# A change to a kernel

A Trainium2 kernel in raw Bass. Each change is traced through the code before it is run; then its result is given, and at the end why.

## The inputs

From the reference program:

~~~python
D_MODEL = 1024
BATCH = 1
SEQ = 1024
DEPTH = 1
EPS = 1e-6
POOL_WINDOWS = (2, 4, 8, 16)
POOL_GROUP = D_MODEL // 8
POOL_WIDTH = len(POOL_WINDOWS) * POOL_GROUP
DIL_PAIRS = ((128, 1), (512, 4), (2048, 16))
DIL_HEADS_PER_GROUP = 4
DIL_HEADS = len(DIL_PAIRS) * DIL_HEADS_PER_GROUP
DIL_HEAD_DIM = 64
DIL_QKV_WIDTH = DIL_HEADS * DIL_HEAD_DIM
DIL_OUT_WIDTH = DIL_HEADS_PER_GROUP * DIL_HEAD_DIM
REL_BUCKETS = 32
REL_MAX_DIST = 2048
SB_HEADS = 4
SB_HEAD_DIM = 128
SB_WIDTH = SB_HEADS * SB_HEAD_DIM
SB_BLOCK = 128
S5_WIDTH = D_MODEL // 2
S5_CH = 16
S5_GROUPS = S5_WIDTH // S5_CH
S5_STATE = 64
FFN_HIDDEN = ((8 * D_MODEL + 3 * 256 - 1) // (3 * 256)) * 256
N_BRANCHES = 4
IN_WIDTH = POOL_WIDTH + 3 * DIL_QKV_WIDTH + 3 * SB_WIDTH + S5_WIDTH
BRANCH_WIDTHS = (POOL_WIDTH, DIL_OUT_WIDTH, SB_WIDTH, S5_WIDTH)
BRANCH_WIDTH = sum(BRANCH_WIDTHS)
DN_HEAD_DIM = 128
DN_WIDTH = D_MODEL // 2
DN_HEADS = DN_WIDTH // DN_HEAD_DIM
SHORT_CONV = 4
GLA_VAL_DIM = 128
def setup_inputs(seed=0):
    out = dict(first_inputs(seed))
    for name, value in second_inputs(seed + 1).items():
        if name != "x":
            out[name + "_2"] = value
    return out
def setup_inputs(seed=0):
    import zlib
    import numpy as np
    out = dict(_drawn_inputs(seed))
    spreads = {}
    factors = {'pool_scale': 3.018,
     's5_a_re': 200.0,
     's5_a_im': 62.72,
     's5_log_dt': 64.0,
     's5_b_re': 64.0,
     's5_b_im': 64.0,
     's5_c_re': 64.0,
     's5_c_im': 64.0,
     'ffn_norm_g': 2.955}
    for name, (base, spread) in spreads.items():
        noise = np.random.default_rng([zlib.crc32(name.encode()), seed]).standard_normal(out[name].shape)
        drawn = base * np.exp(spread * noise) if base else spread * noise
        out[name] = jnp.asarray(drawn.astype(out[name].dtype))
    for name, factor in factors.items():
        out[name] = (out[name] * factor).astype(out[name].dtype)
    return out
~~~

## The kernel

This version passes the check below. Parts that the changes do not touch are left out, as marked.

~~~python
import math
import numpy as np
import concourse.bass as bass
from concourse import mybir
from concourse.alu_op_type import AluOpType as ALU
F32 = mybir.dt.float32
F32R = mybir.dt.float32r
I32 = mybir.dt.int32
ACT = mybir.ActivationFunctionType
AXX = mybir.AxisListType.X
T = 1024
NEG = -1.0e30
# ... lines 13 to 17 left out
DILS = (1, 4, 16)
HN_ = (0, 2, 1, 3)
# ... lines 20 to 34 left out
def shape_constants():
# ... lines 36 to 46 left out
    c["tpos"] = np.broadcast_to(np.arange(T, dtype=np.float32), (128, T))
    cnt = np.zeros((128, 4, 16), np.float32)
    for g, w in enumerate((2, 4, 8, 16)):
        cnt[:, g, :] = np.float32(1.0) / np.minimum(np.arange(16) + 1, w).astype(np.float32)
    c["cnt"] = cnt.reshape(128, 64)
    hot = np.zeros((32, 3, 384), np.float32)
    pen = np.full((128, 3, 384), NEG, np.float32)
    for g, d in enumerate(DILS):
        b = t5_buckets(d)
        for dist in range(129):
            hot[b[dist], g, dist + 127] = 1.0
            pen[:, g, dist + 127] = 0.0
    c["hot"] = np.concatenate([hot.reshape(32, 1152), np.zeros((96, 1152), np.float32)])
# ... lines 60 to 65 stand in the diff
EARLY_DIL = ((1, 2), (1, 4))
EARLY_SB = ((2, 2), (2, 4), (2, 3), (2, 0))
RESIDENT = ((3, 0), (2, 0))
RAW = EARLY_SB[0:3]
EARLY = EARLY_S5 + EARLY_DIL + EARLY_SB
PROJ = [("small", 28)]
for _hp in range(2):
# ... lines 73 to 79 left out
    def tiles(name, fts, kt, k0=0):
        for ft in fts:
            plan.append((name, ft, k0, kt))
    def merge(b, kt, beside=()):
        for ft in range(9):
# ... lines 85 to 95 left out
    tiles("w_in", range(34, 38), 8)
# ... lines 97 to 99 left out
    tiles("w_in", range(0, 4), 8)
    merge(0, 4)
    tiles("w_in", [4, 5], 8)
    for g in range(3):
        tiles("w_in", [10 + 2 * g, 11 + 2 * g, 16 + 2 * g, 17 + 2 * g] + ([6 + 2 * g, 7 + 2 * g] if g < 2 else []), 8)
# ... lines 105 to 107 left out
        tiles("w_in", [22 + h, 26 + h, 30 + h], 8)
# ... lines 109 to 112 left out
    k0 = 0
# ... lines 114 to 121 left out
    k0 = 0
# ... lines 123 to 141 left out
TB = 4 * T
# ... lines 143 to 199 left out
    def give(self, kind, *which):
        return self.count(kind, which, 1)
    def land(self, kind, *which):
        return self.count(kind, which, 16)
    def at(self, kind, which):
        return SEMAPHORE.get(kind, kind), self.value[kind, which] if self.written else 0
class Counted:
    def then_inc(self, *a):
        return self
# ... lines 209 to 212 left out
    def copy(self, *a, **k):
        return self
    def dma_start(self, *a, **k):
        return self
    def matmul(self, *a, **k):
        return self
# ... lines 219 to 228 left out
    def tensor_copy(self, *a, **k):
        return self
    def tensor_reduce(self, *a, **k):
        return self
    def tensor_scalar(self, *a, **k):
        return self
    def tensor_tensor(self, *a, **k):
        return self
    def tensor_tensor_scan(self, *a, **k):
        return self
    def transpose(self, *a, **k):
        return self
# ... lines 241 to 243 left out
    def wait_ge(self, kind, *which):
        if (kind, which) == (self.own, (0,)):
            return
        name, value = self.signals.at(kind, which)
        if value > self.past.get(name, 0):
            self.e.wait_ge(self.signals.sems[name], value)
            self.past[name] = value
    def step(self):
        self.n += 1
        return self.signals.give(self.own, self.n)
# ... lines 254 to 256 left out
    def next_product(self, name, ft, k0=0):
# ... lines 258 to 264 left out
    def take(self, pe, ring, name, *until):
        p = ring[0]
        ring.append(ring.pop(0))
        for x in self.read_by.get(p, ()):
            pe.wait_ge(*x)
        self.read_by[p] = until
        self.place[name] = p
        return self.aps[p]
    def of(self, name):
        return self.aps[self.place[name]]
def build(nc, A, out, scr, spill, bsc, hid):
    from contextlib import ExitStack
    ctx = ExitStack()
    with ctx:
        sig = Signals(lambda kind: ctx.enter_context(nc.semaphore(kind)))
        give, land = sig.give, sig.land
        named = [0]
        def mem(name, addr, shape, dt=F32):
            named[0] += 1
            h = nc.alloc_sbuf_tensor_at(f"{name}_{named[0]}", list(shape), dt, offset=addr)
            return h[tuple(slice(None) for _ in shape)]
# ... lines 286 to 290 left out
        psum = Pairs(pairs)
# ... lines 292 to 294 left out
        ident = mem("ident", base + 1728, [128, 128])
        mod = mem("mod", base + 2240, [128, 48])
        cond = mem("cond", base + 2432, [128, 8])
        comb = mem("comb", base + 2496, [128, 64])
# ... lines 299 to 309 left out
        heap = base0 + 16 * TB
        y_at = heap + 8 * TB
        work_at = heap + 16 * TB
        Y = [mem("yhi", y_at, [128, 4, T], F32R), mem("ylo", y_at + 4 * TB, [128, 4, T], F32R)]
        merged = mem("merged", heap, [128, 8, T])
# ... lines 315 to 319 left out
        def load_weights(sp, i):
# ... lines 321 to 327 left out
            sp.e.dma_start(raws[i % RING][:, 0:kt, :], A[name][ft, :, k0:k0 + kt, :]).then_inc(*land(f"w_raw{i % RING}", i))
        def weights_hi(act, i):
# ... lines 330 to 333 left out
            act.e.copy(whis[place(i)][:, ks, :], raws[i % RING][:, ks, :]).then_inc(*give("w_hi", i))
        def weights_lo(dve, i):
            ks = used_part(i)
            dve.wait_ge("w_hi", i)
            dve.e.tensor_tensor(wlos[place(i)][:, ks, :], raws[i % RING][:, ks, :],
                                whis[place(i)][:, ks, :].bitcast(F32), ALU.subtract).then_inc(*give("w_lo", i))
        def begin_sp(sp, name, ft, k0=0):
# ... lines 341 to 344 left out
        def begin_act(act, name, ft, k0=0):
# ... lines 346 to 349 left out
        def begin_dve(dve, name, ft, k0=0):
            i = dve.next_product(name, ft, k0)
            if 1 <= i and i + 2 < len(PLAN):
                weights_lo(dve, i + 2)
            return i
        dense = [0, 1, 2]
        half = [slice(0, 512), slice(512, 1024)]
# ... lines 357 to 359 left out
        def half_steps(pe, i, ps, xs, hf, order=None, done=True, signal=None):
# ... lines 361 to 370 left out
        def product_steps(pe, ring, name, ft, xs, *until, k0=0, order=None):
            i = pe.next_product(name, ft, k0)
            s, kt = i % RING, PLAN[i][3]
            assert kt == len(xs)
            ps = psum.take(pe, ring, i, *until)
            pe.wait_ge("w_lo", i)
            ins = None
            for at, k in enumerate(order or range(kt)):
                hi, lo, ready = xs[k]
                pe.wait_ge(*ready)
                for n, (w, x) in enumerate(((whis, hi), (whis, lo), (wlos, hi))):
                    for h in range(2):
                        ins = pe.e.matmul(ps[:, h * 512:(h + 1) * 512], w[s][:, k, :], x[:, h * 512:(h + 1) * 512],
                                          start=(at == 0 and n == 0), stop=(at == kt - 1 and n == 2))
                if at == kt - 1:
                    ins.then_inc(*give("prod", i))
                yield
        def product(*args, **kw):
            for _ in product_steps(*args, **kw):
                pass
# ... lines 391 to 406 left out
        def hi_of(act, dst, src, *signal):
            act.e.copy(dst, src).then_inc(*give(*signal))
        def lo_of(dve, dst, src, hi, *signal):
            dve.e.tensor_tensor(dst, src, hi.bitcast(F32), ALU.subtract).then_inc(*give(*signal))
# ... lines 411 to 418 left out
        X = mem("x", heap, [128, 8, T])
# ... lines 420 to 443 left out
        def input_pe(pe):
# ... lines 445 to 451 left out
            steps = [half_steps(pe, i, ps, XNH, 0, done=False) for i, ps in first]
# ... lines 453 to 530 left out
        XNH = [(XH[0][:, k, :], XH[1][:, k, :], (("xn_lo", k, 0), ("xn_lo", k, 1))) for k in range(8)]
        XN = [(hi, lo, ready[1]) for hi, lo, ready in XNH]
# ... lines 533 to 554 left out
            def tt(o, a, b, op):
                dve.wait_ge(*dve.last)
                dve.e.tensor_tensor(o, a, b, op).then_inc(*dve.step())
# ... lines 558 to 679 left out
        for hf in range(2):
            turned = [(f"ut{hf}{fl}{x}", 1) for fl in range(2) for x in range(2)]
# ... lines 682 to 696 left out
        def beside_pe(pe):
# ... lines 698 to 701 left out
            steps = stream()
# ... lines 703 to 901 left out
        def s5_dve(dve):
# ... lines 903 to 905 left out
            for hf in range(2):
# ... lines 907 to 919 left out
                dve.e.scalar_tensor_tensor(flat4(y), flat4(y), -1.0, flat4(cltmp), ALU.mult, ALU.subtract).then_inc(*give("s5_cl", hf))
            dve.wait_ge("s5_cl", 1)
            dve.wait_ge("bsc")
            for hf in range(2):
# ... lines 924 to 936 left out
                dve.e.tensor_tensor(wr, wr, wt, ALU.subtract).then_inc(*give("s5_w", hf, 0))
# ... lines 938 to 958 left out
                S, Cc, P, Q, R = work
# ... lines 960 to 966 left out
                dve.e.tensor_tensor(Q, P, Q, ALU.subtract).then_inc(*give("s5_turn", hf, 0))
# ... lines 968 to 971 left out
                dve.e.tensor_tensor(R, P, R, ALU.subtract).then_inc(*give("s5_turn", hf, 1))
# ... lines 973 to 978 left out
                dve.e.tensor_tensor(R, S, bi, ALU.mult).then_inc(*dve.step())
# ... lines 980 to 982 left out
                dve.e.tensor_tensor(R, S, br, ALU.mult).then_inc(*give("s5_rot", hf))
# ... lines 984 to 997 left out
                dve.e.tensor_tensor(H[0][:, :, 1:128], v8(P)[:, :, 0:127], v8(R)[:, :, 0:127], ALU.subtract).then_inc(*give("s5_h", hf, 0))
                dve.e.tensor_tensor(H[1][:, :, 1:128], v8(Q)[:, :, 0:127], v8(S)[:, :, 0:127], ALU.add).then_inc(*give("s5_h", hf, 1))
# ... lines 1000 to 1025 left out
        def cond_sp(sp, j0):
            adr, _ = COND[j0]
            def load(i):
# ... lines 1029 to 1031 left out
                sp.e.dma_start(adr[i % 3], A["w_ada"][k, :, j * T:(j + 1) * T]).then_inc(*land(f"adr{i % 3}", j0, i))
# ... lines 1033 to 1101 left out
        def merge_act(act, b, clear, branch=None, done=None):
            def gate(ft):
# ... lines 1104 to 1110 left out
                if ft - 2 >= (1 if b == 3 else 0):
                    act.wait_ge("merged", b, ft - 2)
# ... lines 1113 to 1125 left out
        def merge_dve(dve, b, branch=None, beside=iter(()), done=None):
# ... lines 1127 to 1131 left out
            for ft in range(8):
# ... lines 1133 to 1139 left out
                dve.wait_ge("prod", i)
                dve.wait_ge(f"gate_in{ft % 2}" if (b, ft) in EARLY and (b, ft) not in RESIDENT + RAW else "gate", b, ft)
                if b == 3:
                    dve.e.tensor_tensor(merged[:, ft, :], psum.of(i), g, ALU.mult).then_inc(*give("merged", b, ft))
                else:
                    dve.e.tensor_tensor(g, psum.of(i), g, ALU.mult).then_inc(*give("br", b, ft))
                    dve.wait_ge("br", b, ft)
# ... lines 1147 to 1152 stand in the diff
                if done:
                    done(dve, ft)
            for _ in beside:
                pass
        def merge_sp(sp, b, clear, branch=None, beside=iter(())):
            def gate(ft):
                if (b, ft) not in EARLY:
                    begin_sp(sp, "w_gate", b * 8 + ft)
                elif (b, ft) not in RESIDENT:
                    if ft - 2 >= (1 if b == 3 else 0):
                        sp.wait_ge("merged", b, ft - 2)
# ... lines 1164 to 1166 left out
                    sp.e.dma_start(gate_buffer(b, ft), spill[:, 18 + 8 * b + ft, :]).then_inc(*land(f"gate_in{ft % 2}", b, ft))
# ... lines 1168 to 1183 left out
        def early_act(act, gates, into, clear):
            for n, (b, ft) in enumerate(gates):
# ... lines 1186 to 1190 left out
                if (b, ft) in RAW:
                    act.e.copy(into, psum.of(i)).then_inc(*give("gate_raw", b, ft))
# ... lines 1193 to 1200 left out
        def early_sp(sp, gates, into):
            for b, ft in gates:
# ... lines 1203 to 1205 left out
                if (b, ft) not in RESIDENT:
                    sp.wait_ge("gate_raw" if (b, ft) in RAW else "gate", b, ft)
                    sp.e.dma_start(spill[:, 18 + 8 * b + ft, :], into).then_inc(*land("gate_out", b, ft))
# ... lines 1209 to 1221 left out
        def pool_sp(sp):
            sp.wait_ge("merged", 3, 7)
            sp.wait_ge("mod", 1)
            sp.e.dma_start(cnt, A["c_cnt"]).then_inc(*land("c_cnt"))
            sp.e.dma_start(pw, A["pool_w"]).then_inc(*land("c_pw"))
# ... lines 1227 to 1242 left out
        def pool_act(act):
            act.wait_ge("merged", 3, 7)
            act.wait_ge("mod", 1)
            for g in range(4):
# ... lines 1247 to 1250 left out
                act.e.copy(psets[g % 2][0][:, PADW:], psum.of(i)).then_inc(*give("pool_u", g))
# ... lines 1252 to 1259 left out
        def pool_dve(dve):
            dve.wait_ge("merged", 3, 7)
# ... lines 1262 to 1265 left out
            for g in range(4):
# ... lines 1267 to 1285 left out
                dve.e.tensor_tensor(dst[:, PADW:], dst[:, PADW:], u[:, PADW:], ALU.subtract).then_inc(*give("pool_m", g, 2))
                if g >= 1:
                    pool_mix_dve(dve, g - 1)
        def pool_mix_dve(dve, g):
            src = window_tiles(g)[3]
            dve.wait_ge("yp_hi", g)
            lo_of(dve, Y[1][:, g, :], src[:, PADW:], Y[0][:, g, :], "yp_lo", g)
        def pool_rest_sp(sp):
            sp.wait_ge("yp_lo", 3)
        blkm = mem("blk", y_at, [128, 128])
        dbias = mem("dbias", y_at + 512, [128, 4, 256])
        Qs = [mem("Qs", y_at + 4608 + n * 8192, [128, 2, T]) for n in range(2)]
        K2 = mem("K2", y_at + 20992, [128, 2, T])
        Vf = mem("Vf", y_at + 29184, [128, 2, T])
        dil_gate = tile("dgate", y_at + 29184)
        Vt = mem("Vt", y_at + 37376, [128, 8, 256])
# ... lines 1302 to 1314 stand in the diff
            nb = 8 // dil
            return [(v[blk // nb, (blk % nb) * 128:(blk % nb) * 128 + 128, :], o)]
        def dil_stored(eng, u):
            for x in range(2 if u >= 16 else 1):
                eng.wait_ge(f"dil_st{u % 4}{x}", u)
        def dil_sp(sp):
            sp.wait_ge("merged", 0, 7)
            sp.wait_ge("mod", 3)
            sp.e.dma_start(blkm, A["c_blk"]).then_inc(*land("c_blk"))
            def queries(g):
# ... lines 1325 to 1327 left out
                        yield
            for g in range(3):
                sp.wait_ge("bsc")
                if g:
                    sp.wait_ge("dil_sb", 8 * g - 1)
                for n, h in enumerate(HN_):
                    src = bass.AP(tensor=bsc.tensor, offset=bsc.offset + (h * 3 + g) * 384, ap=[[1, 128], [1, 256]])
# ... lines 1335 to 1340 stand in the diff
                for i in range(11):
                    if i > 1:
                        next(side, None)
# ... lines 1344 to 1350 stand in the diff
                for _ in side:
                    pass
        def dil_pe(pe):
            side_ring, s_ring, t_ring, o_ring, k_rings = [2], [3], [1], [0], ([1], [0])
            def queries(ring, g):
                for n, ft in enumerate((4 + 2 * g, 5 + 2 * g)):
                    yield from product_steps(pe, ring, "w_in", ft, XN, ("dil_q", g, n))
            def scores(g, blk):
                u = 8 * g + blk
                W, k0 = dil_width(g, blk)
# ... lines 1361 to 1370 left out
            def values(g, blk):
# ... lines 1372 to 1375 left out
                for h in range(4):
                    pe.wait_ge("dil_e", u, h)
                    for k in range(W // 128):
                        c0 = 256 - W + 128 * k
                        ins = pe.e.transpose(tv[:, h, k, :], dS[u % 3][:, h, c0:c0 + 128], ident)
                ins.then_inc(*give("dil_t", u))
            def outs(g, blk):
                u = 8 * g + blk
                W, k0 = dil_width(g, blk)
                nk = W // 128
# ... lines 1386 to 1395 stand in the diff
                pe.wait_ge("dil_v", g, n)
                transposed(pe, ps, Vf[:, n, :], 8, "dil_vT", g, n)
            for g in range(3):
                if g == 0:
                    drive([queries(dense, 0)])
                for n in range(2):
                    product(pe, k_rings[n], "w_in", 10 + 2 * g + n, XN, ("dil_k", g, n))
                for n, ring in enumerate((side_ring, o_ring)):
                    product(pe, ring, "w_in", 16 + 2 * g + n, XN, ("dil_v", g, n))
                turned(g, 0)
                side = queries(side_ring, g + 1) if g < 2 else early_pe(pe, side_ring, EARLY_DIL)
# ... lines 1407 to 1422 left out
        def dil_act(act):
            def queries(g):
                for n, ft in enumerate((4 + 2 * g, 5 + 2 * g)):
# ... lines 1426 to 1431 left out
                    act.e.copy(Qs[g % 2][:, n, :].rearrange("p (r l) -> p l r", r=DILS[g]),
                               psum.of(i).rearrange("p (l r) -> p l r", r=DILS[g])).then_inc(*give("dil_q", g, n))
                    yield
            def scores(g, blk):
                u = 8 * g + blk
                W, k0 = dil_width(g, blk)
                S, O, st = dS[u % 3], dO[u % 4], dstat[u % 3]
                act.wait_ge("dil_m", u, 1)
                if u >= 4:
# ... lines 1441 to 1447 stand in the diff
                tv = psum.of(f"dilt{u}").rearrange("p (h k q) -> p h k q", h=4, k=2)
                act.wait_ge("dil_t", u)
                if u >= 2:
                    act.wait_ge("dil_o", u - 2)
                act.e.copy(dP[u % 2][:, :, 0:nk, :], tv[:, :, 0:nk, :]).then_inc(*give("dil_p", u))
            act.wait_ge("merged", 0, 7)
            act.wait_ge("mod", 3)
            for g in range(3):
                if g == 0:
                    drive([queries(0)])
                for n in range(4):
# ... lines 1459 to 1463 left out
                    act.e.copy(o, psum.of(i).rearrange("p (l r) -> p l r", r=DILS[g])).then_inc(*give("dil_k" if n < 2 else "dil_v", g, n % 2))
# ... lines 1465 to 1477 left out
        def dil_dve(dve):
            def queries(g):
# ... lines 1480 to 1483 left out
            def scores(g, blk):
                u = 8 * g + blk
                W, k0 = dil_width(g, blk)
                cs = slice(256 - W, 256)
                S, O, st = dS[u % 3], dO[u % 4], dstat[u % 3]
# ... lines 1489 to 1494 left out
                    dve.wait_ge(f"dbias{n}", g)
                dve.e.scalar_tensor_tensor(S[:, :, cs], s4[:, :, cs], 0.125, bv[:, :, cs], ALU.mult, ALU.add).then_inc(*give("dil_sb", u))
                dve.wait_ge("dil_sb", u)
                if g == 2:
                    dve.wait_ge("c_blk")
                    dve.e.tensor_tensor(S[:, :, cs], S[:, :, cs], blkm.unsqueeze(1).to_broadcast([128, 4, 128]), ALU.add).then_inc(*dve.step())
# ... lines 1501 to 1515 stand in the diff
                    dve.wait_ge("dil_o", 8 * g - 1)
                dve.e.tensor_copy(Vt[:, :, 128 * n:128 * n + 128], psum.of(f"dilv{g}{n}").rearrange("p (b f) -> p b f", b=8)).then_inc(*give("dil_vt", g, n))
            dve.wait_ge("ada_mm", 3)
            for g in range(3):
                if g == 0:
                    drive([queries(0)])
# ... lines 1522 to 1525 left out
                turned(g, 0)
                side = queries(g + 1) if g < 2 else early_dve(dve, EARLY_DIL)
                for i in range(11):
                    if i > 1:
                        next(side, None)
                        next(side, None)
                    if i < 8:
                        scores(g, i)
                    if i == 0:
                        turned(g, 1)
                    if 0 <= i - 3 < 8:
# ... lines 1537 to 1547 stand in the diff
        def low_query(dve, h, i):
            dve.e.scalar_tensor_tensor(sb_lows[h][0], psum.of(i), 128.0 ** -0.5, sb_qk[h % 2][0].bitcast(F32), ALU.mult, ALU.subtract).then_inc(*give("sb_ql", h))
        def combine_sp(sp, beside):
            for u in range(20, 24):
# ... lines 1552 to 1576 stand in the diff
        def combine_act(act):
            i = begin_act(act, "w_in", 22)
# ... lines 1579 to 1600 stand in the diff
            tt(dM, dM, m[2], ALU.max)
            dve.wait_ge(*dve.last)
            for g in range(3):
                dve.e.tensor_tensor(dE[:, g, :, :], m[g], dM, ALU.subtract).then_inc(*give("comb_e", g))
            dve.wait_ge("comb_x", 2)
            tt(dD, dE[:, 0, :, :], dn[0], ALU.mult)
            for g in (1, 2):
                tt(dD2, dE[:, g, :, :], dn[g], ALU.mult)
                tt(dD, dD, dD2, ALU.add)
# ... lines 1610 to 1636 stand in the diff
        negU = mem("negU", work_at + TB, [128, 128])
        negO = mem("negO", work_at + TB + 512, [128, 128])
        rU = mem("rU", work_at + TB + 1024, [128, 128], F32R)
        rO = mem("rO", work_at + TB + 1536, [128, 128], F32R)
        sb_qk = [sb_first[0:2], [tile("sbqk", work_at + 6144 + n * TB, F32R) for n in range(2)]]
        low_at = ((y_at + 6 * TB, work_at + 34816), (heap + 4 * TB, heap + 5 * TB), (heap + 6 * TB, heap + 7 * TB), (heap + 4 * TB, heap + 5 * TB))
        sb_lows = [[tile("sblow", at, F32R) for at in pair] for pair in low_at]
        sb_whole = [[tile("sbwhole", at) for at in pair] for pair in low_at]
        sbVt = mem("sbVt", work_at + 14336, [128, 8, 128])
        wk_at = [(work_at + 18432 + 4096 * n, work_at + 18432 + 4096 * n + 2048) for n in range(4)]
# ... lines 1647 to 1650 left out
        def sb_units():
            all_units = []
            for h in range(4):
                for qc in range(2):
                    nk = 4 * qc + 4
# ... lines 1656 to 1661 left out
        def sb_sp(sp):
            sp.wait_ge("merged", 1, 7)
            sp.wait_ge("mod", 5)
            sp.e.dma_start(negU, A["c_negU"]).then_inc(*land("c_negU"))
            for ft in range(4, 8):
                sp.e.dma_start(spill[:, ft - 4, :], merged[:, ft, :]).then_inc(*land(f"away{ft}", "mg"))
# ... lines 1668 to 1672 left out
            for ft in range(4, 8):
                sp.wait_ge(f"away{ft}", "mg")
                sp.e.dma_start(merged[:, ft, :], spill[:, ft - 4, :]).then_inc(*land(f"lane{ft}", "mg"))
        def sb_pe(pe):
            ring, zring, col, oring = [0], [2, 3, 4], [5], [6, 7]
            def scores(u):
                kb, cs = u["kb"], u["cs"]
# ... lines 1680 to 1683 left out
                pe.wait_ge("sb_ql", u["h"])
                pe.wait_ge("sb_kl", u["h"])
                pe.e.matmul(z[:, cs], kT[:, ks], qT[:, u["qs"]], start=True, stop=False)
                pe.e.matmul(z[:, cs], kT[:, ks], qlo[:, u["qs"]], start=False, stop=False)
                pe.e.matmul(z[:, cs], klo[:, ks], qT[:, u["qs"]], start=False, stop=True).then_inc(*give("sb_s", u["n"]))
            def weights(u):
                cs, n = u["cs"], u["n"]
# ... lines 1691 to 1697 left out
                if u["kb"] > 0:
                    c = bank.take(pe, col, f"sbc{n}", ("sb_acc", n, 1))
                    pe.e.matmul(c[:, cs], rO, hi[:, cs], start=True, stop=False)
                    pe.e.matmul(c[:, cs], rO, lo[:, cs], start=False, stop=True).then_inc(*give("sb_e", n, 1))
            def values(u):
                kb, cs, n = u["kb"], u["cs"], u["n"]
# ... lines 1704 to 1707 left out
                pe.e.matmul(ob[:, cs], sbVt[:, kb, :], sbwk[n % 4][0][:, cs], start=u["first"], stop=(kb == 0),
                            skip_group_check=True).then_inc(*give("sb_o", n))
            def qkv(h):
                yield from product_steps(pe, ring, "w_in", 22 + h, XN, ("sb_qc", h))
                yield from product_steps(pe, ring, "w_in", 26 + h, XN, ("sb_kc", h))
                yield from product_steps(pe, ring, "w_in", 30 + h, XN, ("sb_v", h))
            for p in range(2, 8):
                bank.read_by[p] = [x for x in psum.read_by.get(p // 2, ())]
            def turned(h, x):
                ps = bank.take(pe, zring, f"sbvt{h}{x}", ("sb_vt", h, x))
                pe.wait_ge("sb_v", h) if h else pe.wait_ge("sb_q0", 2)
# ... lines 1719 to 1745 left out
        def sb_act(act):
            def scores(u):
                cs, n = u["cs"], u["n"]
# ... lines 1749 to 1752 left out
                act.e.activation(t1[:, cs], z[:, cs], ACT.Abs).then_inc(*act.step())
                act.wait_ge(*act.last)
                act.e.activation(t1[:, cs], t1[:, cs], ACT.Exp, scale=-1.0).then_inc(*act.step())
                act.wait_ge(*act.last)
                act.e.activation(t1[:, cs], t1[:, cs], ACT.Ln, bias=1.0).then_inc(*give("sb_l", n))
            def parts(u):
                cs, n = u["cs"], u["n"]
                _, t2, hi, _ = sbwk[n % 4]
                act.wait_ge("sb_masked" if u["ds"] else "sb_sp", n)
                act.e.copy(hi[:, cs], t2[:, cs]).then_inc(*give("sb_hi", n))
            def weights(u):
                cs, n = u["cs"], u["n"]
                t1, z = sbwk[n % 4][0], bank.of(f"sbz{n}")
                last_e = ("sb_e", n, 1 if u["kb"] > 0 else 0)
                if u["first"]:
                    act.wait_ge(*last_e)
                    act.e.activation(t1[:, cs], z[:, cs], ACT.Exp).then_inc(*give("sb_w", n))
                else:
                    act.wait_ge("sb_z", n)
                    act.e.activation(t1[:, cs], t1[:, cs], ACT.Exp).then_inc(*give("sb_w", n))
            def values(u):
                if u["kb"] == 0:
                    h, qc = u["h"], u["qc"]
                    act.wait_ge("sb_o", u["n"])
                    act.e.copy(Y[0][:, h, qc * 512:qc * 512 + 512], bank.of(f"sbo{h}{qc}")).then_inc(*give("ysb_hi", h, qc))
            def qkv(h):
                for name, ft, fn in (("sb_q", 22, None), ("sb_k", 26, None), ("sb_v", 30, None)):
# ... lines 1780 to 1790 left out
                    if name == "sb_q":
# ... lines 1792 to 1794 left out
                        else:
                            for ft in range(4, 8):
                                act.wait_ge(f"away{ft}", "mg")
                        act.e.mul(sb_whole[h][0], psum.of(i), 128.0 ** -0.5).then_inc(*give("sb_qc", h))
                    if name == "sb_v":
                        act.wait_ge("prod", i)
                        act.wait_ge("sb_vT", h - 1, 1)
                        act.e.copy(sbv, psum.of(i)).then_inc(*give("sb_v", h))
                    yield
            act.wait_ge("merged", 1, 7)
            act.wait_ge("mod", 5)
            act.wait_ge("c_negU")
            act.e.copy(rU, negU).then_inc(*give("sb_ones", 0))
            act.wait_ge("sb_mo")
            act.e.copy(rO, negO).then_inc(*give("sb_ones", 1))
# ... lines 1810 to 1844 left out
        def sb_dve(dve):
            def scores(u):
                cs, n = u["cs"], u["n"]
                t1, t2 = sbwk[n % 4][0:2]
                dve.wait_ge("sb_l", n)
                dve.e.scalar_tensor_tensor(t2[:, cs], bank.of(f"sbz{n}")[:, cs], 0.0, t1[:, cs], ALU.max, ALU.add).then_inc(*give("sb_sp", n))
            def parts(u):
                cs, n = u["cs"], u["n"]
                _, t2, hi, lo = sbwk[n % 4]
                dve.wait_ge("sb_hi", n)
                dve.e.tensor_tensor(lo[:, cs], t2[:, cs], hi[:, cs].bitcast(F32), ALU.subtract).then_inc(*give("sb_lo", n))
            def weights(u):
                cs, n = u["cs"], u["n"]
# ... lines 1858 to 1862 left out
                else:
# ... lines 1864 to 1866 left out
                    dve.e.tensor_tensor(t1[:, cs], z[:, cs], sbacc[:, cs], ALU.add).then_inc(*give("sb_z", n))
                if u["kb"] > 0:
# ... lines 1869 to 1872 left out
                    dve.e.tensor_tensor(sbacc[:, cs], sbacc[:, cs], bank.of(f"sbc{n}")[:, cs], ALU.add).then_inc(*give("sb_acc", n, 1))
# ... lines 1874 to 1898 left out
            dve.wait_ge("merged", 1, 7)
            dve.e.memset(negO, -1.0).then_inc(*give("sb_mo"))
            def turned(h):
# ... lines 1902 to 2432 left out
        def down_half(pe, f, ft, hf, hs, inside=None):
# ... lines 2434 to 2440 left out
            steps = half_steps(pe, i, ps, [(hi, lo, (ready, ready)) for hi, lo, ready in hs], hf, signal=again)
# ... lines 2442 to 2594 left out
        HX = [(hi, lo, ready[1]) for hi, lo, ready in HX1]
# ... lines 2596 to 2851 left out
        for kind, ft in PROJ:
# ... lines 2853 to 2870 left out
        GQ = [tile("gq", at_ft(4)), tile("gq", at_ft(0))]
        GK = [tile("gk", at_ft(5)), tile("gk", at_ft(1))]
# ... lines 2873 to 2877 left out
        GS = [mem("GS", at_heap(4), [128, 16, 128]) for _ in range(2)]
# ... lines 2879 to 3007 left out
        def gla_dve(dve, hp, step):
            b, tA, tB, bl = gb_[hp], gA[hp], gB[hp], gbl[hp]
            q, k, S = GQ[hp], GK[hp], GS[hp]
# ... lines 3011 to 3134 left out
        def proj_pe(pe):
# ... lines 3136 to 3172 left out
            for slot, (kind, ft) in enumerate(PROJ):
                gla_steps(pe, gla_pe, slot, ("st1",) if slot > 2 else ("gate",))
                if slot == 2:
                    steps = half_steps(pe, *first[2], HX1, 1)
# ... lines 3177 to 3181 left out
                elif slot in ST1_IN:
                    dense.append(dense.pop(0))
                    steps = product_steps(pe, dense, "w_in2", ft, HX, until[slot])
# ... lines 3185 to 3615 left out
        def chunk_pe(pe):
            rc = [banks[4 + h] for h in range(4)]
            for c in range(8):
                if c:
                    for h in range(4):
# ... lines 3621 to 3624 left out
                        pe.e.matmul(rc[h][:, 384:512], St_[h][c % 2], FT[h][0][:, chunk(c)], start=False, stop=False,
                                    skip_group_check=True).then_inc(*give("rc_k", c, h))
                yield
                for h in range(4):
# ... lines 3629 to 3639 left out
                    pe.e.matmul(rc[h][:, 128:256], Z[:, b, s], rb_[h] if c else VT[h][:, 0, :], start=(c == 0), stop=True,
                                skip_group_check=True).then_inc(*give("rc_v", c, h))
# ... lines 3642 to 3686 left out
                            dve.e.tensor_copy(Sn, p3).then_inc(*give("S", 1, h))
# ... lines 3688 to 3690 left out
                            dve.e.scalar_tensor_tensor(Sn, St_[h][c % 2], gl[:, c, h:h + 1], p3, ALU.mult, ALU.add).then_inc(*give("S", c + 1, h))
# ... lines 3692 to 3813 left out
        O_ORDER = (4, 5, 6, 7, 0, 1, 2, 3)
        OX = [(XH[0][:, k, :], XH[1][:, k, :], [("ox_lo", k, hf) if k < 4 else (f"away{k}", "back") for hf in range(2)]) for k in range(8)]
# ... lines 3816 to 3828 left out
        def o_pe(pe, begun):
# ... lines 3830 to 3837 left out
            for hf in range(2):
                for ft in range(0 if hf else 2, 8):
                    i, ps = opened(pe, dense, "w_o", ft, ("x1", ft, hf))
                    steps = half_steps(pe, i, ps, OX, hf, order=O_ORDER)
# ... lines 3842 to 4048 left out
        psum.read_by, psum.place = {}, {}
# ... lines 4050 to 4057 left out
def layouts(i):
# ... lines 4059 to 4087 left out
    st = lambda v: v.reshape(16, 128, 16)
# ... lines 4089 to 4104 left out
def kernel(**inputs):
# ... lines 4106 to 4109 left out
    A = {k: nc.dram_tensor("in_" + k, v.shape, F32, kind="ExternalInput").ap() for k, v in arrays.items()}
    out = nc.dram_tensor("out_0", (128, 8, T), F32, kind="ExternalOutput").ap()
    scr = nc.dram_tensor("scr", (3, T, 264), F32, kind="Internal").ap()
    spill = nc.dram_tensor("spill", (128, 50, T), F32, kind="Internal").ap()
# ... lines 4114 to 4119 left out
~~~

## The check

Each version is built for the chip and then run in the instruction-level simulator with its race detector on. The run must end, and the outputs must be finite and agree with the reference within bounds. A version can fail by a data race, a semaphore race, a deadlock, NaN or inf, wrong values, a read of memory that it has not written, or a refusal by the build. The simulator fills memory that was never written with NaN and refuses most reads of bytes that still belong to an earlier tile. The race detector takes semaphore waits and drains, with what follows from them, as order. Queue order serves between TensorE's matmuls and transposes, except in the row-tile case below; on another engine it does not order a compute instruction's write after an earlier compute instruction's read, whatever the distance. It also counts as data races, when nothing orders them, two engines on one PSUM bank and 32-partition quadrant, reads included; two matmuls from different row tiles of one tiling mode into one bank and quadrant; and two Pool instructions in which different Q7 cores both read or both write the same 16 partitions, the cores being counted from each operand's start partition. A wait on an engine's compute instruction covers its earlier compute instructions. Most reads of SBUF or PSUM bytes last written under another tensor's name are refused, padding included.

## Change 1, to the kernel above

~~~diff
--- before.py
+++ after.py
@@ -60,6 +60,11 @@
     c["pen"] = pen.reshape(128, 1152)[0:4]
     blk = np.where(i[:, None] // 64 == i[None, :] // 64, 0.0, NEG).astype(np.float32)
     c["blk"] = blk
+    sel = np.zeros((12, 6, 128), np.float32)
+    for g in range(3):
+        for n, h in enumerate(HN_):
+            sel[4 * g + n, 2 * g + h // 2, 64 * (h % 2):64 * (h % 2) + 64] = 1.0
+    c["sel"] = sel
     return {k: np.ascontiguousarray(v) for k, v in c.items()}
 CONST_SHAPES = {k: v.shape for k, v in shape_constants().items()}
 EARLY_S5 = ((3, 2), (3, 4), (3, 6), (0, 0), (0, 2), (0, 4), (0, 6), (1, 0), (1, 6), (2, 6), (3, 0))
@@ -1147,6 +1152,8 @@
                     dve.wait_ge("merged", BEFORE[b], ft)
                     if b == 2 and ft >= 4:
                         dve.wait_ge(f"lane{ft}", "mg")
+                    if b == 1 and ft >= 2:
+                        dve.wait_ge(f"lane{ft}", "dm")
                     dve.e.tensor_tensor(merged[:, ft, :], merged[:, ft, :], g, ALU.add).then_inc(*give("merged", b, ft))
                 next(beside, None)
                 next(beside, None)
@@ -1302,13 +1309,14 @@
         dS = [mem("dS", y_at + 45568 + n * TB, [128, 4, 256]) for n in range(3)]
         dP = [mem("dP", y_at + 57856 + n * TB, [128, 4, 2, 128]) for n in range(2)]
         dstat = [mem("dstat", y_at + 66048 + 64 * n, [128, 8]) for n in range(3)]
-        dO = [mem("dO", y_at + 66240 + 1088 * n, [128, 264]) for n in range(4)]
+        dO = [mem("dO", y_at + 66240 + 64 * n, [128, 8]) for n in range(4)]
+        OT = [mem("OT", heap + (2 + 2 * g) * TB, [128, 2, T]) for g in range(3)]
         def dil_width(g, blk):
             full = (g == 0 and blk > 0) or (g == 1 and blk % 2 == 1)
             return (256, (blk - 1) * 128) if full else (128, blk * 128)
         def dil_stores(g, blk):
             dil = DILS[g]
-            v = scr[g].rearrange("(l r) c -> r l c", r=dil)
+            v = scr[g].rearrange("(l r) c -> r l c", r=dil)[:, :, 0:8]
             o = dO[blk % 4]
             if g == 2:
                 return [(v[2 * blk + x], o[64 * x:64 * x + 64, :]) for x in range(2)]
@@ -1335,6 +1343,8 @@
                     sp.e.dma_start(dbias[:, n, :], src).then_inc(*land(f"dbias{n}", g))
                 if g == 0:
                     drive([queries(0)])
+                    for ft in range(2, 8):
+                        sp.e.dma_start(spill[:, 10 + ft, :], merged[:, ft, :]).then_inc(*land(f"away{ft}", "dm"))
                 for ft in (10 + 2 * g, 11 + 2 * g, 16 + 2 * g, 17 + 2 * g):
                     begin_sp(sp, "w_in", ft)
                 side = queries(g + 1) if g < 2 else early_sp(sp, EARLY_DIL, dil_gate)
@@ -1344,7 +1354,6 @@
                         next(side, None)
                     if i >= 3:
                         u = 8 * g + i - 3
-                        sp.wait_ge("dil_oc", u)
                         sp.wait_ge("dil_e", u, 3)
                         for x, (to, of) in enumerate(dil_stores(g, i - 3)):
                             sp.e.dma_start(to, of).then_inc(*land(f"dil_st{u % 4}{x}", u))
@@ -1386,10 +1395,12 @@
                 ps = psum.take(pe, o_ring, f"dilo{u}", ("dil_oc", u))
                 pe.wait_ge("dil_p", u)
                 pe.wait_ge("dil_vt", g, 1)
-                for n, h in enumerate(HN_):
+                for f in range(2):
                     for k in range(nk):
-                        ins = pe.e.matmul(ps[:, 64 * h:64 * h + 64], dP[u % 2][:, n, k, :], Vt[:, k0 // 128 + k, 64 * h:64 * h + 64],
-                                          start=(k == 0), stop=(k == nk - 1))
+                        for x in range(2):
+                            h = 2 * f + x
+                            ins = pe.e.matmul(ps[64 * x:64 * x + 64, 128 * f:128 * f + 128], Vt[:, k0 // 128 + k, 64 * h:64 * h + 64],
+                                              dP[u % 2][:, HN_.index(h), k, :], start=(k == 0), stop=(k == nk - 1), skip_group_check=True)
                 ins.then_inc(*give("dil_o", u))
             def turned(g, n):
                 ps = psum.take(pe, (t_ring, o_ring)[n], f"dilv{g}{n}", ("dil_vt", g, n))
@@ -1441,7 +1452,7 @@
                     dil_stored(act, u - 4)
                 for h in range(4):
                     act.e.activation(S[:, h, 256 - W:256], S[:, h, 256 - W:256], ACT.Exp, bias=st[:, h:h + 1],
-                                     accum_out=O[:, 260 + h:261 + h]).then_inc(*give("dil_e", u, h))
+                                     accum_out=O[:, 4 + h:5 + h]).then_inc(*give("dil_e", u, h))
             def values(g, blk):
                 u = 8 * g + blk
                 nk = dil_width(g, blk)[0] // 128
@@ -1501,15 +1512,17 @@
                     dve.wait_ge(*dve.last)
                 if u >= 4:
                     dil_stored(dve, u - 4)
-                dve.e.tensor_reduce(O[:, 256:260], S[:, :, cs], AXX, ALU.max).then_inc(*give("dil_m", u, 0))
+                dve.e.tensor_reduce(O[:, 0:4], S[:, :, cs], AXX, ALU.max).then_inc(*give("dil_m", u, 0))
                 dve.wait_ge("dil_m", u, 0)
                 if u >= 3:
                     dve.wait_ge("dil_e", u - 3, 3)
-                dve.e.tensor_scalar(st[:, 0:4], O[:, 256:260], -1.0, None, ALU.mult).then_inc(*give("dil_m", u, 1))
+                dve.e.tensor_scalar(st[:, 0:4], O[:, 0:4], -1.0, None, ALU.mult).then_inc(*give("dil_m", u, 1))
             def outs(g, blk):
                 u = 8 * g + blk
                 dve.wait_ge("dil_o", u)
-                dve.e.tensor_copy(dO[u % 4][:, 0:256], psum.of(f"dilo{u}")[:, 0:256]).then_inc(*give("dil_oc", u))
+                for ft in range(2, 8):
+                    dve.wait_ge(f"away{ft}", "dm")
+                dve.e.tensor_copy(OT[g][:, :, 128 * blk:128 * blk + 128], psum.of(f"dilo{u}")[:, 0:256].rearrange("p (f q) -> p f q", f=2)).then_inc(*give("dil_oc", u))
             def turned(g, n):
                 dve.wait_ge("dil_vT", g, n)
                 if g:
@@ -1537,11 +1550,16 @@
                         outs(g, i - 3)
                 for _ in side:
                     pass
-        dR = mem("dR", work_at + 2 * TB, [128, 3, 8, 264])
-        dM = mem("dM", work_at + 2 * TB + 25344, [128, 8, 4])
-        dE = mem("dE", work_at + 2 * TB + 25472, [128, 3, 8, 4])
-        dD = mem("dD", work_at + 2 * TB + 25856, [128, 8, 4])
-        dD2 = mem("dD2", work_at + 2 * TB + 25984, [128, 8, 4])
+        small_at = work_at + 7 * TB
+        dR = mem("dR", small_at, [128, 3, 8, 8])
+        dM = mem("dM", small_at + 768, [128, 8, 4])
+        dEa = mem("dE", small_at + 896, [128, 8, 12])
+        dE = dEa.rearrange("p a (g n) -> p g a n", g=3)
+        dD = mem("dD", small_at + 1280, [128, 8, 4])
+        dD2 = mem("dD2", small_at + 1408, [128, 8, 4])
+        sel_raw = mem("selraw", small_at + 1536, [12, 6, 128])
+        sel = mem("sel", work_at + 4 * TB, [12, 6, 128], F32R)
+        dW = [mem("dW", work_at + (2 + n) * TB, [12, T], F32R) for n in range(2)]
         SG[1] = [tile("sg", work_at + n * TB) for n in range(2)]
         sb_first = [tile("sbfirst", y_at + 3 * TB, F32R), tile("sbfirst", y_at + 7 * TB, F32R), tile("sbfirst", y_at + 2 * TB)]
         YDIL = [(Y[0][:, f, :], Y[1][:, f, :], ("yd_lo", f)) for f in range(2)]
@@ -1552,25 +1570,45 @@
                 dil_stored(sp, u)
             sp.wait_ge("dil_o", 23)
             for g in range(3):
-                sp.e.dma_start(dR[:, g, :, :], scr[g].rearrange("(a p) c -> p a c", p=128)).then_inc(*land(f"dR{g}"))
+                sp.e.dma_start(dR[:, g, :, :], scr[g].rearrange("(a p) c -> p a c", p=128)[:, :, 0:8]).then_inc(*land(f"dR{g}"))
+            sp.e.dma_start(sel_raw, A["c_sel"]).then_inc(*land("c_sel"))
             for ft in (22, 26, 30):
                 begin_sp(sp, "w_in", ft)
-            sp.wait_ge("yd_t", 1)
+            sp.wait_ge("dil_b", 1, 2)
+            sp.wait_ge("comb", 1)
+            for ft in range(2, 8):
+                sp.wait_ge(f"away{ft}", "dm")
+                sp.e.dma_start(merged[:, ft, :], spill[:, 10 + ft, :]).then_inc(*land(f"lane{ft}", "dm"))
             for _ in range(4):
                 next(beside)
         def combine_pe(pe, beside):
-            for n, ft in enumerate((22, 26)):
-                product(pe, dense, "w_in", ft, XN, (("sb_ql", "sb_kl")[n], 0))
-            steps = product_steps(pe, dense, "w_in", 30, XN, ("sb_q0", 2))
-            for _ in range(3):
+            product(pe, dense, "w_in", 22, XN, ("sb_ql", 0))
+            ps = psum.take(pe, [3], "dilw", ("dw_lo",))
+            pe.wait_ge("comb_w", 2)
+            for a in range(8):
+                ins = pe.e.transpose(ps[0:12, 128 * a:128 * a + 128], dEa[:, a, :], ident)
+            ins.then_inc(*give("yd_t", 0))
+            def weighted():
+                for f in range(2):
+                    for g in range(3):
+                        ps = psum.take(pe, ([3], [0])[(3 * f + g) % 2], f"dilw{f}{g}", ("dil_x", f, g))
+                        pe.wait_ge("dw_lo")
+                        pe.wait_ge("sel_r")
+                        for hf in range(2):
+                            for m in range(2):
+                                ins = pe.e.matmul(ps[:, half[hf]], sel[:, 2 * g + f, :], dW[m][:, half[hf]], start=(m == 0), stop=(m == 1))
+                        ins.then_inc(*give("dil_b", f, g))
+                        yield
+            weights = weighted()
+            steps = product_steps(pe, dense, "w_in", 26, XN, ("sb_kl", 0))
+            for n in range(8):
                 next(steps)
-            for f, ring in enumerate((dense[0:1], [3])):
-                ps = psum.take(pe, ring, f"yd{f}", ("yd_lo", f))
-                pe.wait_ge("comb", 1)
-                for a in range(8):
-                    ins = pe.e.transpose(ps[:, a * 128:(a + 1) * 128], dR[:, 0, a, 128 * f:128 * f + 128], ident)
-                ins.then_inc(*give("yd_t", f))
+                if n >= 2:
+                    next(weights, None)
             for _ in steps:
+                pass
+            product(pe, dense, "w_in", 30, XN, ("sb_q0", 2))
+            for _ in weights:
                 pass
             for _ in range(4):
                 next(beside)
@@ -1579,22 +1617,26 @@
             for g in range(3):
                 act.wait_ge("comb_e", g)
                 act.e.activation(dE[:, g, :, :], dE[:, g, :, :], ACT.Exp).then_inc(*give("comb_x", g))
+            act.wait_ge("c_sel")
+            act.e.copy(sel, sel_raw).then_inc(*give("sel_r"))
             act.wait_ge("prod", i)
             act.e.mul(sb_first[0], psum.of(i), 128.0 ** -0.5).then_inc(*give("sb_q0", 0))
+            act.wait_ge("yd_t", 0)
+            act.e.copy(dW[0], psum.of("dilw")[0:12, :]).then_inc(*give("dw_hi"))
             i = begin_act(act, "w_in", 26)
             act.wait_ge("prod", i)
             act.e.copy(sb_first[1], psum.of(i)).then_inc(*give("sb_q0", 1))
             i = begin_act(act, "w_in", 30)
             for f in range(2):
-                act.wait_ge("yd_t", f)
-                hi_of(act, Y[0][:, f, :], psum.of(f"yd{f}"), "yd_hi", f)
+                act.wait_ge("comb", f)
+                hi_of(act, Y[0][:, f, :], OT[0][:, f, :], "yd_hi", f)
             act.wait_ge("prod", i)
             act.e.copy(sb_first[2], psum.of(i)).then_inc(*give("sb_q0", 2))
         def combine_dve(dve, beside):
             queries = begin_dve(dve, "w_in", 22)
             ts, tt, stt, cp = s5_small(dve)
-            m = [dR[:, g, :, 256:260] for g in range(3)]
-            dn = [dR[:, g, :, 260:264] for g in range(3)]
+            m = [dR[:, g, :, 0:4] for g in range(3)]
+            dn = [dR[:, g, :, 4:8] for g in range(3)]
             for g in range(3):
                 dve.wait_ge(f"dR{g}")
             tt(dM, m[0], m[1], ALU.max)
@@ -1610,27 +1652,34 @@
             dve.wait_ge(*dve.last)
             dve.e.reciprocal(dD, dD).then_inc(*dve.step())
             for g in range(3):
-                if g == 1:
-                    keys = begin_dve(dve, "w_in", 26)
-                    dve.wait_ge("sb_q0", 0)
-                    low_query(dve, 0, queries)
-                tt(dE[:, g, :, :], dE[:, g, :, :], dD, ALU.mult)
                 dve.wait_ge(*dve.last)
-                for h in range(4):
-                    v = dR[:, g, :, 64 * h:64 * h + 64]
-                    dve.e.tensor_tensor(v, v, dE[:, g, :, HN_[h]:HN_[h] + 1].to_broadcast([128, 8, 64]), ALU.mult).then_inc(*dve.step())
-            y = dR[:, 0, :, 0:256]
-            dve.wait_ge(*dve.last)
-            dve.e.tensor_tensor(y, y, dR[:, 1, :, 0:256], ALU.add).then_inc(*give("comb", 0))
-            dve.wait_ge("comb", 0)
-            dve.e.tensor_tensor(y, y, dR[:, 2, :, 0:256], ALU.add).then_inc(*give("comb", 1))
-            begin_dve(dve, "w_in", 30)
+                dve.e.tensor_tensor(dE[:, g, :, :], dE[:, g, :, :], dD, ALU.mult).then_inc(*give("comb_w", g))
+            keys = begin_dve(dve, "w_in", 26)
+            dve.wait_ge("sb_q0", 0)
+            low_query(dve, 0, queries)
+            dve.wait_ge("dw_hi")
+            dve.e.tensor_tensor(dW[1], psum.of("dilw")[0:12, :], dW[0].bitcast(F32), ALU.subtract).then_inc(*give("dw_lo"))
+            for f in range(2):
+                turned = [OT[g][:, f, :].rearrange("p (r l) -> p l r", r=DILS[g]) for g in range(3)]
+                for g in range(3):
+                    dve.wait_ge("dil_b", f, g)
+                    w = psum.of(f"dilw{f}{g}").rearrange("p (l r) -> p l r", r=DILS[g])
+                    dve.e.tensor_tensor(turned[g], turned[g], w, ALU.mult).then_inc(*give("dil_x", f, g))
+                if f == 0:
+                    begin_dve(dve, "w_in", 30)
+                y = OT[0][:, f, :]
+                for g in (1, 2):
+                    dve.wait_ge("dil_x", f, 2)
+                    yv = y.rearrange("p (l r) -> p l r", r=DILS[g])
+                    if g == 2:
+                        dve.wait_ge("comb_y", f)
+                    dve.e.tensor_tensor(yv, yv, turned[g], ALU.add).then_inc(*give("comb_y" if g == 1 else "comb", f))
+            next(beside)
             dve.wait_ge("sb_q0", 1)
             lo_of(dve, sb_lows[0][1], psum.of(keys), sb_first[1], "sb_kl", 0)
-            next(beside)
             for f in range(2):
                 dve.wait_ge("yd_hi", f)
-                lo_of(dve, Y[1][:, f, :], psum.of(f"yd{f}"), Y[0][:, f, :], "yd_lo", f)
+                lo_of(dve, Y[1][:, f, :], OT[0][:, f, :], Y[0][:, f, :], "yd_lo", f)
             for _ in range(3):
                 next(beside)
         sbv = tile("sbv", work_at)
~~~

### Trace

1. The hunks, in order.
- `shape_constants`: new `c["sel"]`, shape (12, 6, 128).
- `merge_dve`: for b == 1 and ft >= 2, a wait on `lane{ft}`, "dm".
- Dilated buffers: `dO` shrinks to [128, 8], and `OT[g]` of [128, 2, T] appears at `heap + (2 + 2 * g) * TB`. Stores move 8 columns of `scr`.
- `dil_sp`: `merged[:, ft, :]`, ft 2 to 7, goes to `spill[:, 10 + ft, :]` with `away{ft}`, "dm". The wait on `dil_oc` goes.
- `outs` on PE: products transposed into partition halves 0-63 and 64-127.
- `accum_out` and the maxima move to columns 4:8 and 0:4. `outs` on DVE copies to `OT`.
- Combine buffers: `dR`, `dEa`, `sel_raw`, `sel`, `dW` are placed anew.
- `combine_sp`, `combine_pe`, `combine_act`, `combine_dve`: weights are transposed, broadcast by `sel`, multiplied into `OT`, summed into `OT[0]`. SP restores `merged`.

2. `sel` and head order. `HN_ = (0, 2, 1, 3)` is its own inverse. For g=0, n=1, h=2, row 1 feeds slice 1, columns 0-63. For g=2, n=3, h=3, row 11 feeds slice 5, columns 64-127. PE reads `sel[:, 2 * g + f, :]`, the same index. `OT` holds head h at partition `64 * (h % 2)`, f = h // 2. These agree.

3. `outs` on PE. For f=0, k=0, x=0, the stationary operand is `Vt[:, k0//128, 0:64]`, the moving one is `dP[u % 2][:, 0, 0, :]`, and the output is `ps[0:64, 0:128]`. x=1 writes `ps[64:128, 0:128]`. Can one start flag spoil another open sum? By the Trainium skill's page on PSUM, first_mm clears bits over the bank and the quadrants written. x=0 takes quadrants 0 and 1, x=1 takes 2 and 3. f=1 starts only after f=0 has finished both k, and cleared bits leave its data. All contract over 128 partitions, so there is one row tile. Nothing is lost.

4. Statistics. `tensor_reduce` writes O[:, 0:4] and gives `dil_m`, u, 0. ACT waits `dil_m`, u, 1 and adds O[:, 4:8], giving `dil_e`, u, 0..3. SP waits `dil_e`, u, 3 and stores 8 columns. The lost `dil_oc` wait guarded the output columns, which are no longer in `dO`. Reuse at u=4 waits `dil_stored(0)` on both engines. Later `dR` reads only columns 0:8 of `scr`, all stored.

5. Does `OT` overwrite live `merged` rows? `OT[0]` covers heap+2TB to +4TB, rows 2 and 3. `OT[1]` is rows 4 and 5, and `OT[2]` rows 6 and 7. SP stored those rows after `merged`, 0, 7, and DVE waits all six `away{ft}`, "dm" before each copy. The copies out come first. Spill slots 12 to 17 lie below the gates at 18 and above slots 0 to 3 of the "mg" copies. Any other use of them stands in left-out lines.

6. Placement of the small buffers. `small_at` is work_at+28672. `dR` takes 768 bytes, `dM` 128, `dE` 384, `dD` and `dD2` 128 each, so `sel_raw` starts at +1536 and ends at +4608 = work_at+33280. `dP[1]` spans work_at+29184 to 33280. SP waits `dil_o`, 23 before loading `dR` and `sel_raw`, and that covers earlier PE reads of `dP`. `dW` at work_at+8192 to 16384 and `sel` at +16384 to 19456 lie over `Vt`, `dS[0]` and `dS[1]`, whose last readers are PE instructions before `dil_o`, 23. ACT writes `sel` after `c_sel`, issued behind that wait. `dW` is written after `yd_t`, 0, later still on PE. Closed.

7. PSUM in the combine. `dilw` takes pair 3. The six broadcasts take pairs 3, 0, 3, 0, 3, 0, each `take` waiting on the previous reader. Could product 26 hold pair 0 while a broadcast waits for it? That depends on the rotation of `dense`, whose earlier takes are partly left out. From [0, 1, 2], product 22 holds 0, product 26 holds 1 and product 30 holds 2. Then the second broadcast waits `sb_ql`, 0, which DVE gives in `low_query` before it handles any broadcast. The printed lines show no cycle.

8. DVE arithmetic in the combine. For f=0: `dil_x`, 0, 0..2 multiply the three views in place. The adds wait `dil_x`, 0, 2, then `comb_y`, 0, and give `comb`, 0. The views map position (r l) to token l*dil + r, as the store does. f=1 gives `comb`, 1. Values agree.

9. Is the restore ordered after every use of `OT`? SP runs `sp.wait_ge("dil_b", 1, 2)`, `sp.wait_ge("comb", 1)`, then for ft=2 waits `away2`, already met, and starts `sp.e.dma_start(merged[:, ft, :], spill[:, 10 + ft, :])`. ft=2 is heap+2TB, exactly `OT[0][:, 0, :]`, and ft=3 is `OT[0][:, 1, :]`. For ft 4 to 7, the last readers are DVE adds before `comb`, 1, so those rows are safe.

10. Readers of `OT[0]` after `comb`. ACT: `act.wait_ge("comb", f)` then `hi_of(act, Y[0][:, f, :], OT[0][:, f, :], "yd_hi", f)`. The read at f=1 is released by the same `comb`, 1 that releases SP. The read at f=0 follows `comb`, 0 but nothing makes SP wait for `yd_hi`, 0. DVE: after `comb`, 1 come `next(beside)`, the wait on `sb_q0`, 1, the `sb_kl` subtraction, a wait on `yd_hi`, f, and then `lo_of(dve, Y[1][:, f, :], OT[0][:, f, :], ...)`. Both DVE reads stand after the increment SP waits on.

11. Does some other wait close this? `dil_b`, 1, 2 is a PE increment, before either DVE read and with no wait for ACT's. `away{ft}` was met long before. `yd_hi` and `yd_lo` are never waited on by SP before these transfers. The `lane{ft}` waits protect only the later merge, not the readers here. So the DMA write of rows 2 and 3 is unordered with ACT's reads and with DVE's reads.

12. Ranking. The missing order exists on every schedule: DMA writes to heap+2TB to +4TB against `hi_of` and `lo_of` on `OT[0]`. The transfer could land before DVE's `lo_of`, which would then meet bytes named `merged`, or give wrong low parts. The unordered pair with ACT's read is met no later than that, so a data race is the expected first report. The left-out lines on `dense` and spill use remain a small uncertainty.

Verdict before the run: it fails with a data race (chance of passing: 4 in 100).

### Result

The version failed with a data race.

~~~text
RaceCondition: Single-core race (core 0)
WRITE(merged_31_79) without proper synchronization with prior op READ(OT_135_183) which is DVE instruction #593, but this WRITE is only synchronized with DVE instructions through #591. The current op is SDMA packets on HWDGE queue of SP (qSPDynamicHW) engines 0,1,2,3,4,5,6,7,8,9,10,11,12,13,14,15 (#217 on engine 0).
Prior Instruction I-21796 : DVE TensorTensor wait:S[parts_hi]>=29 out=[dt.float32r@ylo_30_78_set:[[4096, 128], [1, 1024]]] in=[dt.float32@OT_135_183_set:[[2048, 128], [1, 1024]], dt.float32@yhi_29_77_set:[[4096, 128], [1, 1024]]] op=AluOpType.subtract  update:S[parts_lo]++1
Current Instruction I-27093 :  SP DMACopy wait:S[away2]>=32 out=[dt.float32@merged_31_79_set+2048:[[8192, 128], [1, 1024]]] in=[dt.float32@spill_set+12288:[[51200, 128], [1, 1024]]] queue=qSPDynamicHW mode=Copy oob_is_err=True cce_op=AluOpType.bypass single_packet=False ant_dge_precooked=True  update:S[lane2]+=16
~~~

## Trying a fix

Steps 9 to 11 found it. DVE #593 is `lo_of` reading `OT[0]` (OT_135) for f=0, while the SP copy into `merged` row 2 (merged_31_79_set+2048) is ordered only through DVE #591, consistent with the `comb`, 1 wait. SP must wait for `yd_lo`, 1, which also follows both ACT reads.

~~~diff
--- before.py
+++ after.py
@@ -1576,5 +1576,5 @@
                 begin_sp(sp, "w_in", ft)
             sp.wait_ge("dil_b", 1, 2)
-            sp.wait_ge("comb", 1)
+            sp.wait_ge("yd_lo", 1)
             for ft in range(2, 8):
                 sp.wait_ge(f"away{ft}", "dm")
@@ -1675,5 +1675,4 @@
                         dve.wait_ge("comb_y", f)
                     dve.e.tensor_tensor(yv, yv, turned[g], ALU.add).then_inc(*give("comb_y" if g == 1 else "comb", f))
-            next(beside)
             dve.wait_ge("sb_q0", 1)
             lo_of(dve, sb_lows[0][1], psum.of(keys), sb_first[1], "sb_kl", 0)
@@ -1681,5 +1680,5 @@
                 dve.wait_ge("yd_hi", f)
                 lo_of(dve, Y[1][:, f, :], OT[0][:, f, :], Y[0][:, f, :], "yd_lo", f)
-            for _ in range(3):
+            for _ in range(4):
                 next(beside)
         sbv = tile("sbv", work_at)
~~~

`yd_lo`, 1 follows both `lo_of` reads, and each of those waits for its `yd_hi`, so every reader of `OT[0]` precedes the restore. The new risk is a deadlock: SP's `next(beside)` steps now stand behind `yd_lo`. DVE's first step therefore moves after `yd_lo`, and the total stays four. ACT takes no `beside` step before `yd_hi`. Left-out weight and PSUM order, or a second hidden fault, remains the main doubt. Chance of passing: 83 in 100.

The patched version passed the check.

The run confirms that the patched order ends without a race or deadlock and with agreeing values; it was not run on a chip. The patch cures the fault. "SP must wait for `yd_lo`, 1" holds only for row 3: row 2 needs `yd_lo`, 0, and rows 4 to 7 need nothing later than `comb`, 1, so the copies of those five rows wait for more than they need. Whether `next(beside)` had to move was a guess at left-out lines.

## Why change 1 failed

The rule, from the check's text, is that waits and drains, with what follows from them, order the DMA's write after an earlier read. A wait for the add that finishes `OT[0]` does not cover subtractions issued after that add.

Before the change these values were read from PSUM `yd{f}`, and no printed line of the combine touched `merged`.

A chip would be exposed too: the Trainium skill's overview calls unsynced access to the same memory a real hazard. Whether the DMA would win is not run.

The trace in hindsight. Steps 9 to 11 hold and decided it. Step 12's "met no later than that", about ACT's read, follows from the code, since DVE waits for `yd_hi`, f before each `lo_of`; the message itself names only the DVE read. By the printed lines ACT's read at each f is unordered as well, and the patched version covers both through `yd_lo`, 1. Step 6 omits that `small_at` at work_at+28672 also overlaps the last 512 bytes of `dP[0]`; the `dil_o`, 23 wait covers that. Step 7 assumed the order of `dense`, and step 5 left other uses of spill slots 12 to 17 open; the patched version keeps both, which settles them for the simulator only.

To carry over. When results are parked in borrowed rows and a DMA restores those rows, list every reader of the parked bytes, and check that the DMA's waits, with what follows from them, cover each one on every engine; a wait for the last writer alone does not cover the reads that come after it, on its own engine or on another.
